# A change to a kernel

A Trainium2 kernel in raw Bass. Each change is traced through the code before it is run; then its result is given, and at the end why.

## The inputs

From the reference program:

~~~python
D_MODEL = 1024
BATCH = 1
SEQ = 256
DEPTH = 1
N_HEADS = 16
N_KV_GROUPS = 4
HEADS_PER_GROUP = N_HEADS // N_KV_GROUPS
D_QK = 96
D_V = 64
CMP_BLOCK = 32
CMP_STRIDE = 16
CMP_HIDDEN = 256
SLC_BLOCK = 64
SLC_TOPN = 16
SLC_QUERY_BLOCK = 64
WINDOW = 512
WIN_QUERY_BLOCK = 128
ATTN_SCALE = D_QK ** -0.5
FORCE_BONUS = 1e6
N_BUCKETS = 32
MAX_DISTANCE = 128
CONV_CHANNELS = D_MODEL
CONV_WIDTH = 31
PEER_HEADS = 8
PEER_NKEYS = 128
PEER_EXPERTS = PEER_NKEYS * PEER_NKEYS
PEER_DQ = 256
PEER_TOPK = 16
PEER_TOKEN_BLOCK = 128
Q_COLS = N_HEADS * D_QK
K_COLS = N_KV_GROUPS * D_QK
V_COLS = N_KV_GROUPS * D_V
NSA_GATE_COLS = 3 * N_HEADS
GLU_COLS = 2 * CONV_CHANNELS
MERGE_COLS = 2 * D_MODEL
IN_SPLITS = (Q_COLS, K_COLS, K_COLS, K_COLS, V_COLS, V_COLS, V_COLS, NSA_GATE_COLS, GLU_COLS, MERGE_COLS)
IN_COLS = sum(IN_SPLITS)
NORM_EPS = 1e-6
NEG_INF = -1e30
kernel_name = 'hybrid_nsa_conformer_peer_block'
~~~

The reference program's inputs, by name, type and shape:

~~~text
x: float32 [1, 256, 1024]
c: float32 [1, 1024]
w_ada: float32 [1, 1024, 6144]
b_ada: float32 [1, 6144]
g_pre_mix: float32 [1, 1024]
g_post_mix: float32 [1, 1024]
g_pre_ffn: float32 [1, 1024]
g_post_ffn: float32 [1, 1024]
rel_table: float32 [32, 16]
w_in: float32 [1, 1024, 7600]
cmp_w1k: float32 [1, 3072, 256]
cmp_w2k: float32 [1, 256, 96]
cmp_pos_k: float32 [1, 32, 96]
cmp_w1v: float32 [1, 2048, 256]
cmp_w2v: float32 [1, 256, 64]
cmp_pos_v: float32 [1, 32, 64]
w_attn_out: float32 [1, 1024, 1024]
conv_w: float32 [1, 31, 1, 1024]
conv_b: float32 [1, 1024]
conv_ln_g: float32 [1, 1024]
conv_ln_b: float32 [1, 1024]
w_conv_out: float32 [1, 1024, 1024]
w_out: float32 [1, 1024, 1024]
peer_wq: float32 [1, 1024, 2048]
peer_subkeys: float32 [1, 8, 2, 128, 128]
peer_u: float32 [1, 16384, 1024]
peer_v: float32 [1, 16384, 1024]
~~~

## The kernel

This version passes the check below. Parts that the changes do not touch are left out, as marked.

~~~python
from contextlib import ExitStack
import numpy as np
import concourse.bass as bass
from concourse import mybir
F32 = mybir.dt.float32
I32 = mybir.dt.int32
U32 = mybir.dt.uint32
ALU = mybir.AluOpType
ACT = mybir.ActivationFunctionType
AX = mybir.AxisListType.X
P = 128
D = 1024
DT = D // P
SEQ = 256
TT = SEQ // P
HEADS = 16
GROUPS = 4
REP = HEADS // GROUPS
DQK = 96
DV = 64
CMP_L = 32
CMP_ST = 16
NCMP = SEQ // CMP_ST - 1
NBLK = SEQ // CMP_ST
NFAR = (P - CMP_L) // CMP_ST + 1
NCG = GROUPS * NBLK - 1
HID = 256
SCALE = DQK ** -0.5
BUCKETS = 32
MAXDIST = 128
TAPS = 31
PADT = TAPS - 1
PH = 8
NK = 128
TOPK = 16
NE = PH * TOPK
REV = 2 * SEQ - 1
COPIES = 16
EPS = 1e-6
NEG = -1e30
RING = 8
ROUND = 8
CH = 4
CPT = NE // CH
HU = 1
SEG = HU * TOPK // CH
UNITS = TT * CPT // SEG
CO_FIRST = 2
CO_UNITS = [(j, ks) for j in range(CO_FIRST, DT)
            for ks in ((range(0, 4), range(4, 8)) if j % 3 == 1 else (range(0, 3), range(3, 6), range(6, 8)))]
CO_END = {n: j for n, (j, ks) in enumerate(CO_UNITS) if DT - 1 in ks}
T_GLU, T_MERGE, T_QUAD, T_VC, T_V, T_CO, T_AO, T_OUT, T_WQ, TILES = 0, 16, 32, 53, 55, 63, 71, 79, 87, 103
BLK = P - DQK
KAT = 8
EVACS = [1] * T_QUAD + [2] * (T_VC - T_QUAD) + [4] * (T_V - T_VC)
T_REV, T_W1 = 28, T_V
SOON, SLOTS, LATE = 12, 16, 84
ATTN_FREE, MERGED_FREE, HALF_FREE, OUT_FREE = 1, 6, 8, 10
STEPS = [(m, (0,)) for m in range(6)]
# ... lines 60 to 62 left out
SCORED = [[1 + min(i for i, (mm, ts) in enumerate(STEPS) if mm == m and t in ts) for m in range(2 * PH)]
          for t in range(TT)]
WQ_ORDER = [m for m, ts in STEPS if TT - 1 in ts]
DEEP = 4
LAST = 3
C_BADA, C_GPM, C_GOM, C_GPF, C_GOF, C_CB, C_LG, C_LB, C_CW = 0, 48, 56, 64, 72, 80, 88, 96, 104
NCOLS = C_CW + TAPS * DT
VHALF = (2 * GROUPS * DV + 3 * HEADS) // 2
def row_places():
    order, place, before, seen = list(range(SOON)), [], [], {}
    for n in range(TT * NE):
        if n == LATE:
            order = list(range(SOON, SLOTS)) + order
        s = order.pop(0)
        order.append(s)
        place.append(s)
        before.append(seen.get(s, (0, -1)))
        seen[s] = (before[n][0] + 1, n)
    return place, before
PLACE, BEFORE = row_places()
WQ_PLACES = tuple(range(RING + DT, RING + DT + 6))
def tile_places():
    place, turn, prior, last = [], [], [], {}
    for n in range(TILES):
        m = n - T_WQ
        s = n % RING if n < T_OUT else RING + n - T_OUT if m < 0 else WQ_PLACES[m % 6]
        place.append(s)
        prior.append(last.get(s, -1))
        turn.append(turn[prior[n]] + 1 if s in last else 2 if T_OUT <= n < T_WQ else 1)
        last[s] = n
    return place, turn, prior
SLOT, TURN, PRIOR = tile_places()
def used(n):
    return n + 1 if n < T_WQ else T_WQ + 1 + WQ_ORDER.index(n - T_WQ)
OUT_BANK = (2, 6)
MERGE_BANK = [4, 0, 1, 5] + [4, 5] * 2
MERGE_BANK_BEFORE = [max((q for q in range(n) if MERGE_BANK[q] == MERGE_BANK[n]), default=-1)
                     for n in range(TT * DT // 2)]
def landed(n):
    return 16 * (BEFORE[n][0] + 1)
def shares_of(c):
    return [(s, s + 1) for s in range(CH)] if c >= TT * CPT - LAST else [(0, CH)]
def shares_done(c):
    return c + (CH - 1) * max(0, c - (TT * CPT - LAST))
class Chain:
    def __init__(self, eng, sem):
        self.eng, self.sem, self.n, self.k = eng, sem, 0, 0
    def add(self, ins):
        ins.then_inc(self.sem, 1)
        self.k += 1
        return self.n + self.k
    def link(self, ins):
        self.eng.wait_ge(self.sem, self.add(ins))
    def enter(self, i, per):
        self.base, self.per = self.n + self.k, per
        self.n, self.k = self.base + i * per, 0
    def leave(self, times):
        assert self.k == self.per, self.k
        self.n, self.k = self.base + self.per * times, 0
def build(nc, a, out):
    ctx = ExitStack()
    with ctx:
        def sb(name, shape, dt=F32):
            return ctx.enter_context(nc.sbuf_tensor(name, shape, dt))
        def sem(name):
            return ctx.enter_context(nc.semaphore(name))
# ... lines 129 to 144 left out
        V = sb("V", [P, TT, 2 * GROUPS * DV])
# ... lines 146 to 152 left out
        h2 = sig[:, 8:16, :].rearrange("p a b -> p (a b)").rearrange("p (t d) -> p t d", t=TT)
# ... lines 154 to 160 left out
        rows = [sc[:, 2 * D:3 * D], sc[:, 3 * D:4 * D], sig[:, 12:16, :].rearrange("p a b -> p (a b)"),
                V[:, :, :].rearrange("p a b -> p (a b)")]
        query = qT[:, 0:4, :]
        h2T = qT[:, 4:12, :]
# ... lines 165 to 170 left out
        S = pair[:, :].rearrange("p (u b t) -> p u b t", u=4, b=2)
# ... lines 172 to 175 left out
        PT = arena[:, 4:8, :].rearrange("p a b -> p (a b)").rearrange("p (u k t) -> p u k t", u=2, t=512)
        scaled = [sc[:, 1024:2048], sc[:, 1024:2048]]
# ... lines 178 to 197 left out
        vec4 = sb("vec4", [P, 4, DT])
# ... lines 199 to 214 left out
        Z = sb("Z", [P, 2, 2])
# ... lines 216 to 224 left out
        rstd = sb("rstd", [P, 8])
        stdc = sb("stdc", [P, SEQ])
        parts = sb("parts", [P, 8])
        bias = sb("bias", [P, 4])
        EU = SEG * CH
# ... lines 230 to 245 left out
        pb = ctx.enter_context(nc.psum_tensor("pb", [P, 8, 512], F32))
# ... lines 247 to 257 left out
        v_sc, v_p, v_pc, a_o = sem("v_sc"), sem("v_p"), sem("v_pc"), sem("a_o")
# ... lines 259 to 262 left out
        p_tk, p_tv, w1v_in = sem("p_tk"), sem("p_tv"), sem("w1v_in")
        a_cexp, a_exp, a_pt, a_pct, a_h2T, a_q, a_wexp = (
            sem(n) for n in ("a_cexp", "a_exp", "a_pt", "a_pct", "a_h2T", "a_q", "a_wexp"))
        a_s = sem("a_s")
        a_turn, a_gl, a_dg = sem("a_turn"), sem("a_gl"), sem("a_dg")
        p_rev, p_xT, p_mean, p_var, p_hk, p_kc, p_hv, p_vc = (
            sem(n) for n in ("p_rev", "p_xT", "p_mean", "p_var", "p_hk", "p_kc",
                             "p_hv", "p_vc"))
        p_cs, p_s, p_t, p_ct, p_o, p_h2T, p_sc, p_out, p_q = (
            sem(n) for n in ("p_cs", "p_s", "p_t", "p_ct", "p_o", "p_h2T",
                             "p_sc", "p_out", "p_q"))
        v_chain, v_xs, v_hT, v_y, v_pos, v_sq, v_yn, v_zb = (
            sem(n) for n in ("v_chain", "v_xs", "v_hT", "v_y", "v_pos", "v_sq", "v_yn", "v_zb"))
        v_cs, v_csub, v_mx, v_m, v_x2, v_h2 = (
            sem(n) for n in ("v_cs", "v_csub", "v_mx", "v_m", "v_x2",
                             "v_h2"))
        v_idx, v_wsub, v_cf, v_out = sem("v_idx"), sem("v_wsub"), sem("v_cf"), sem("v_out")
        row_in = [sem(f"row_in{i}") for i in range(SLOTS)]
        v_dot, p_row_used = sem("v_dot"), sem("p_row_used")
        o_done = sem("o_done")
        v_vec, p_vec, a_vec, rows_out, rows_in = (sem(n) for n in ("v_vec", "p_vec", "a_vec", "rows_out", "rows_in"))
        v_ys, v_first, a_pack = sem("v_ys"), sem("v_first"), sem("a_pack")
        a_half, v_bias, v_hi = sem("a_half"), sem("v_bias"), sem("v_hi")
        rev_dram = nc.dram_tensor("rev_scratch", (HEADS, COPIES, REV), F32).ap()
        rows_dram = nc.dram_tensor("rows_scratch", (4 * DT, P), F32).ap()
        def group_of(gi):
            return divmod(gi, GROUPS)
        def evacuated(n):
            return sum(EVACS[:n + 1])
        def unit_keys(n):
            tt, g = group_of(n // REP)
            return tt, g * REP + n % REP, g, n % REP, P * (tt + 1)
        NU = TT * HEADS
        block = ctx.enter_context(nc.Block())
        @block.sync
        def _(sp):
# ... lines 299 to 311 left out
            def load(n):
                if PRIOR[n] >= 0:
                    sp.wait_ge(ring_used, used(PRIOR[n]))
                if n == T_OUT:
                    sp.wait_ge(v_mx, 2 * NU)
                if n == T_OUT + 4:
                    sp.wait_ge(p_o, GROUPS * TT)
                if n == T_WQ + 5:
                    sp.wait_ge(ring_used, T_WQ)
                sp.dma_start(tile_at[SLOT[n]], a["w_stream"][n]).then_inc(ring_in[SLOT[n]], 16)
# ... lines 322 to 376 left out
            def rows_load(v):
                g.dma_start(rows[v], rows_dram[v * DT:(v + 1) * DT].rearrange("j p -> (j p)").partition_broadcast(P)
                            ).then_inc(rows_in, 16)
# ... lines 380 to 411 left out
        def _(pe):
# ... lines 413 to 415 left out
            for j in range(DT):
# ... lines 417 to 419 left out
                if j % 2:
                    last.then_inc(p_xT, 1)
            def column_tile(bank, tile, src, ready=None, count=lambda k: k + 1):
                w = tile_at[SLOT[tile]]
                pe.wait_ge(ring_in[SLOT[tile]], 16 * TURN[tile])
                for k in range(DT):
                    if ready is not None:
                        pe.wait_ge(ready, count(k))
                    last = mm(pb[:, bank, 0:SEQ], w[:, k * P:(k + 1) * P], src[:, k, :],
                              start=(k == 0), stop=(k == DT - 1))
                last.then_inc(ring_used, 1)
            def projection(first, last):
                for n in range(first, last):
                    pe.wait_ge(a_evac, evacuated(n - (8 if n < 12 else 4)))
                    column_tile(n % 4, n, hT)
            pe.wait_ge(a_xh, 4)
# ... lines 436 to 447 left out
            def token_tile(k, tile, src, banks, width):
                w = ring[:, SLOT[tile], :]
                pe.wait_ge(ring_in[SLOT[tile]], 16 * TURN[tile])
                for t in range(TT):
                    for hf in range(2):
                        last = mm(pb[:, banks[t] + hf, 0:width], src[:, k, t * P:(t + 1) * P],
                                  w[:, hf * width:(hf + 1) * width], start=(k == 0), stop=(k == DT - 1))
                last.then_inc(ring_used, 1)
# ... lines 456 to 476 left out
            def hidden_transposed(u, bank):
                for hh in range(2):
                    last = nc.tensor.transpose(pb[:, bank, hh * 64:hh * 64 + NCG], htok[:, u, hh * P:(hh + 1) * P],
                                               ident[0:NCG, 0:NCG])
                return last
# ... lines 482 to 493 left out
            def conv_out(j, bank):
                column_tile(bank, T_CO + j, y, ready=None if j else a_z)
# ... lines 496 to 508 left out
            def cmp_scores(gi):
                tt, g = group_of(gi)
                if gi >= 3:
                    pe.wait_ge(a_o, 2 * (gi - 2))
                for hh in range(REP):
                    last = mm(pb[:, 6 + (gi + 1) % 2, hh * NCMP:(hh + 1) * NCMP], qT[0:DQK, g * REP + hh, tt * P:(tt + 1) * P],
                              kcT[:, g * NBLK:g * NBLK + NCMP], start=True, stop=True)
                last.then_inc(p_cs, 1)
            def cmp_transposes(gi):
                pe.wait_ge(v_pc, gi + 1)
                if gi >= 1:
                    pe.wait_ge(a_pct, gi)
                else:
                    pe.wait_ge(a_vc, 1)
                for hh in range(REP):
                    last = nc.tensor.transpose(pb[0:NCMP, 5, hh * P:(hh + 1) * P], Sc[:, hh, :], ident[:, :])
                last.then_inc(p_ct, 1)
            def scores(n):
                tt, h, g, hh, keys = unit_keys(n)
                if n >= 2:
                    pe.wait_ge(v_mx, 2 * (n - 1))
                mm(pb[:, n % 2, 0:2 * keys], qT[0:DQK, h, tt * P:(tt + 1) * P], kT[0:DQK, g, 1:3, 0:keys],
                   start=True, stop=True).then_inc(p_s, 1)
# ... lines 532 to 561 left out
            def attention_out_half(t, j):
                tile = T_AO + j
                if t == 0:
                    pe.wait_ge(ring_in[SLOT[tile]], 16 * TURN[tile])
                q, side = divmod(t * DT + j, 2)
                if side == 0 and MERGE_BANK_BEFORE[q] >= 0:
                    pe.wait_ge(v_m, MERGE_BANK_BEFORE[q] + 1)
                for k in range(DT):
                    last = mm(pb[:, MERGE_BANK[q], side * P:(side + 1) * P], tile_at[SLOT[tile]][:, k * P:(k + 1) * P],
                              hT[:, k, t * P:(t + 1) * P], start=(k == 0), stop=(k == DT - 1))
                last.then_inc(ring_used if t else p_ao, 1)
            def conv_pieces(n):
                j, ks = CO_UNITS[n] if n < len(CO_UNITS) else (DT, ())
                for k in ks:
                    if k == 0:
                        pe.wait_ge(ring_in[SLOT[T_CO + j]], 16 * TURN[T_CO + j])
                        pe.wait_ge(v_zb, j)
                    last = mm(pb[:, 4, 0:SEQ], ring[:, SLOT[T_CO + j], k * P:(k + 1) * P], y[:, k, :],
                              start=(k == 0), stop=(k == DT - 1))
                    if k == DT - 1:
                        last.then_inc(ring_used, 1)
# ... lines 583 to 608 left out
            def out_part(t, k, hfs=(0, 1)):
                tile = T_OUT + k
                if 0 in hfs:
                    pe.wait_ge(v_m, (t * DT + k) // 2 + 1)
                    if t == 0:
                        pe.wait_ge(ring_in[SLOT[tile]], 16 * TURN[tile])
                for hf in hfs:
                    last = mm(pb[:, OUT_BANK[t] + hf, :], y[:, k, t * P:(t + 1) * P],
                              tile_at[SLOT[tile]][:, hf * 512:(hf + 1) * 512], start=(k == 0), stop=(k == DT - 1))
                return last
            def h2_transposes(t):
                for j in range(DT):
                    if j % 4 == 0:
                        pe.wait_ge(v_h2, 3 if t else 1 + j // 4)
                    last = nc.tensor.transpose(pb[:, OUT_BANK[t] + j // 4, (j % 4) * P:(j % 4 + 1) * P],
                                               h2[:, t, j * P:(j + 1) * P], ident[:, :])
                    if j % 4 == 3:
                        last.then_inc(p_h2T, 1)
            def expert_chunk(c):
                t, i = divmod(c, CPT)
                for e in range(CH):
                    n = c * CH + e
                    pe.wait_ge(row_in[PLACE[n]], landed(n))
                    pe.wait_ge(a_dg, n + 1)
                    for hf in range(2):
                        last = mm(pb[:, 4 + 2 * t + hf, :], diag[:, c % DEEP, e, :],
                                  rowat[PLACE[n]][:, D + hf * 512:D + (hf + 1) * 512],
                                  start=(i == 0 and e == 0), stop=False, skip_group_check=True)
                    last.then_inc(p_row_used, 1)
            def subkey_scores(i):
                m, ts = STEPS[i]
                pe.wait_ge(a_q, i + 1)
                if i >= 2:
                    pe.wait_ge(a_s, i - 1)
                for t in ts:
                    last = mm(pb[:, 2 + i % 2, t * NK:(t + 1) * NK], query[:, i % 4, t * P:(t + 1) * P],
                              subk[:, m, :], start=True, stop=True)
                last.then_inc(p_sc, 1)
            def query_columns(i):
                m, ts = STEPS[i]
                if i >= 2:
                    pe.wait_ge(a_q, i - 1)
                if len(ts) == TT:
                    column_tile(i % 2, T_WQ + m, h2T)
                    return
                pe.wait_ge(ring_in[SLOT[T_WQ + m]], 16 * TURN[T_WQ + m])
                for k in range(DT):
                    if k % 4 == 0:
                        pe.wait_ge(a_h2T, 2 * ts[0] + k // 4 + 1)
                    last = mm(pb[:, i % 2, 0:P], tile_at[SLOT[T_WQ + m]][:, k * P:(k + 1) * P],
                              h2T[:, k, ts[0] * P:(ts[0] + 1) * P], start=(k == 0), stop=(k == DT - 1))
                last.then_inc(ring_used if ts[0] else p_q, 1)
            pe.wait_ge(a_pt, NU)
            for hf in range(2):
                for k in range(DT):
                    last = out_part(0, k, (hf,))
                last.then_inc(p_out, 1)
            pe.wait_ge(a_o, 2 * GROUPS * TT)
            for j in range(4):
                attention_out_half(1, j)
            h2_transposes(0)
            pe.wait_ge(sub_in, 16)
            query_columns(0)
            query_columns(1)
            subkey_scores(0)
            subkey_scores(1)
            for j in range(4, DT):
                attention_out_half(1, j)
            for k in range(4):
                out_part(1, k).then_inc(ring_used, 1)
            query_columns(2)
            query_columns(3)
            subkey_scores(2)
            subkey_scores(3)
            for k in range(4, DT):
                out_part(1, k).then_inc(ring_used, 1)
            query_columns(4)
            expert_chunk(0)
            query_columns(5)
            subkey_scores(4)
            subkey_scores(5)
            h2_transposes(1)
            pe.wait_ge(a_h2T, 4)
            query_columns(6)
            for c in range(1, TT * CPT):
                expert_chunk(c)
                if c + 5 < len(STEPS):
                    subkey_scores(c + 5)
                if c + 6 < len(STEPS):
                    query_columns(c + 6)
        @block.scalar
        def _(act):
            fn = nc.scalar.activation
            act.wait_ge(s_c, 16)
            fn(cact, cact, ACT.Silu).then_inc(a_c, 1)
# ... lines 704 to 707 left out
            act.wait_ge(a_ss, TT)
            fn(std[:, 0:TT], ss[:, 0:TT], ACT.Sqrt, scale=1.0 / D, bias=eps[:, :]).then_inc(a_std, 1)
            for b in range(4):
                act.wait_ge(p_xT, b + 1)
                fn(y[:, 2 * b:2 * b + 2, :], pb[:, 4 + b, :].rearrange("p (a t) -> p a t", a=2),
                   ACT.Copy).then_inc(a_xh, 1)
            def evac(n, dst, func):
                act.wait_ge(ring_used, max(n + 1, ROUND))
                fn(dst, pb[:, n if n < ROUND else n % 4, 0:SEQ], func).then_inc(a_evac, 1)
            for n in range(T_MERGE):
                j = n // 2
# ... lines 719 to 722 left out
                if n == 13:
                    act.wait_ge(p_rev, 1)
                    fn(revsb, pb[0:HEADS, 4, :], ACT.Copy, scale=1.0 / SCALE).then_inc(a_rev, 1)
            for n in range(T_MERGE, T_QUAD):
                evac(n, sig[:, n - T_MERGE, :], ACT.Sigmoid)
            def head_columns(quad, i):
                if quad < GROUPS:
                    return qT[:, quad * REP + i, :]
                return kT[:, i, quad - GROUPS, :]
# ... lines 732 to 754 left out
            act.wait_ge(p_var, 1)
            fn(stdc[:, :], pb[:, 4, SEQ:2 * SEQ], ACT.Sqrt, bias=eps[:, :]).then_inc(a_stdc, 1)
            fn(turned[:, :], eps[:, :], ACT.Gelu_apprx_tanh).then_inc(a_turn, 1)
            act.wait_ge(p_hk, 2)
# ... lines 759 to 763 left out
            for j in range(DT):
                fn(y[:, j, :], y[:, j, :], ACT.Silu, scale=cols[:, C_LG + j:C_LG + j + 1],
                   bias=cols[:, C_LB + j:C_LB + j + 1]).then_inc(a_z, 1)
            act.wait_ge(p_kc, 1)
            fn(kcT[:, :], pb[0:DQK, 6, 256:256 + NCG], ACT.Copy).then_inc(a_kc, 1)
# ... lines 769 to 775 left out
            def exps(n):
                tt, h, g, hh, keys = unit_keys(n)
                for b in range(2):
                    act.wait_ge(v_mx, 2 * n + b + 1)
                    fn(S[:, n % 4, b, 0:keys], S[:, n % 4, b, 0:keys], ACT.Exp, scale=-1.0, bias=nm[:, n % 2, b:b + 1],
                       accum_out=Z[:, n % 2, b:b + 1]).then_inc(a_exp, 1)
            def probabilities_out(n):
                tt, h, g, hh, keys = unit_keys(n)
                gi = n // REP
                act.wait_ge(p_t, n + 1)
                if gi >= 2 and hh == 0:
                    act.wait_ge(p_o, gi - 1)
                fn(PT[:, gi % 2, 0:2 * (tt + 1), hh * P:(hh + 1) * P],
                   pb[:, 2 + n % 2, 0:2 * P * (tt + 1)].rearrange("p (k t) -> p k t", t=P), ACT.Copy).then_inc(a_pt, 1)
            def attention_out(gi):
                tt, g = group_of(gi)
                act.wait_ge(p_o, gi + 1)
                o = pb[0:DV, 6 + gi % 2, :].rearrange("p (a b t) -> p a b t", b=2, t=P)
                for odd in range(2):
                    fn(hT[odd * DV:(odd + 1) * DV, 2 * g:2 * g + 2, tt * P:(tt + 1) * P], o[:, :, odd, :],
                       ACT.Copy).then_inc(a_o, 1)
            for n in range(NU + 2):
                gi = n // REP
                if n < NU:
                    exps(n)
                    if n % REP == 0:
                        act.wait_ge(v_csub, gi + 1)
                        fn(Sc[:, :, :], Sc[:, :, :], ACT.Exp, scale=SCALE).then_inc(a_cexp, 1)
                if n >= 2:
                    probabilities_out(n - 2)
# ... lines 806 to 815 left out
            def root(n, i, col):
                act.wait_ge(v_bias, n)
                act.wait_ge(a_ss, i)
                fn(std[:, col:col + 1], parts[:, 2 * n - 1:2 * n], ACT.Sqrt, scale=1.0 / D, bias=bias[:, n - 1:n]
                   ).then_inc(a_std, 1)
            def first_norms():
                for hf, done in enumerate((a_half, a_ss)):
                    act.wait_ge(p_out, hf + 1)
                    fn(junk[:, hf * 512:(hf + 1) * 512], pb[:, OUT_BANK[0] + hf, :], ACT.Square,
                       accum_out=parts[:, hf:hf + 1]).then_inc(done, 1)
                root(1, TT + 1, 2)
                for hf, done in enumerate((a_half, a_ss)):
                    act.wait_ge(v_x2, hf + 1)
                    fn(junk[:, hf * 512:(hf + 1) * 512], x[:, 0, hf * 512:(hf + 1) * 512], ACT.Square,
                       accum_out=parts[:, 2 + hf:3 + hf]).then_inc(done, 1)
                root(2, TT + 2, 4)
            def out_norm(t):
                act.wait_ge(ring_used, T_WQ)
                fn(squares[t], pb[:, OUT_BANK[t]:OUT_BANK[t] + 2, :].rearrange("p a b -> p (a b)"), ACT.Square,
                   accum_out=ss[:, 2 + t:3 + t]).then_inc(a_ss, 1)
                act.wait_ge(a_ss, TT + 2 * t + 1)
                fn(std[:, 2 + t:3 + t], ss[:, 2 + t:3 + t], ACT.Sqrt, scale=1.0 / D, bias=eps[:, :]).then_inc(a_std, 1)
            def ffn_norm(t):
                act.wait_ge(v_x2, t + 2)
                fn(squares[t], x[:, t, :], ACT.Square, accum_out=ss[:, 4 + t:5 + t]).then_inc(a_ss, 1)
                act.wait_ge(a_ss, TT + 2 * t + 2)
                fn(std[:, 4 + t:5 + t], ss[:, 4 + t:5 + t], ACT.Sqrt, scale=1.0 / D, bias=eps[:, :]).then_inc(a_std, 1)
            def h2_out(t):
                for b in range(2):
                    act.wait_ge(p_h2T, 2 * t + b + 1)
                    fn(h2T[:, 4 * b:4 * b + 4, t * P:(t + 1) * P], pb[:, OUT_BANK[t] + b, :].rearrange("p (a t) -> p a t", a=4),
                       ACT.Copy).then_inc(a_h2T, 1)
            def unit_exp(k):
                act.wait_ge(v_wsub, k + 1)
                fn(wgt[:, SEG * k:SEG * (k + 1), :], wgt[:, SEG * k:SEG * (k + 1), :], ACT.Exp).then_inc(a_wexp, 1)
            def gelu_next():
                fn(turned[:, :], eps[:, :], ACT.Gelu_apprx_tanh).then_inc(a_turn, 1)
            def coefficients(c):
                b = c % DEEP
                if c >= DEEP:
                    act.wait_ge(p_row_used, (c - DEEP + 1) * CH)
                for f, (lo, hi) in enumerate(shares_of(c)):
                    act.wait_ge(v_dot, c * CH + hi)
                    fn(gl[:, b, lo:hi], dot[:, b, lo:hi], ACT.Gelu_apprx_tanh).then_inc(a_gl, 1)
                    act.wait_ge(v_cf, shares_done(c) + f + 1)
                    for s in range(lo, hi):
                        fn(diag[:, b, s, :], ident[:, :], ACT.Copy, scale=cf[:, b, s:s + 1]).then_inc(a_dg, 1)
            def score_out(i):
                m, ts = STEPS[i]
                act.wait_ge(p_sc, i + 1)
                fn(ssb[:, ts[0]:ts[-1] + 1, m, :],
                   pb[:, 2 + i % 2, ts[0] * NK:(ts[-1] + 1) * NK].rearrange("p (t k) -> p t k", k=NK),
                   ACT.Copy).then_inc(a_s, 1)
            def query_out(i):
                m, ts = STEPS[i]
                if ts == (0,):
                    act.wait_ge(p_q, i + 1)
                else:
                    act.wait_ge(ring_used, used(T_WQ + m))
                fn(query[:, i % 4, ts[0] * P:(ts[-1] + 1) * P], pb[:, i % 2, 0:len(ts) * P], ACT.Copy).then_inc(a_q, 1)
            first_norms()
            h2_out(0)
            query_out(0)
            query_out(1)
            score_out(0)
            score_out(1)
            unit_exp(0)
            gelu_next()
            query_out(2)
            query_out(3)
            score_out(2)
            score_out(3)
            coefficients(0)
            fn(turned[:, :], eps[:, :], ACT.Sqrt).then_inc(a_turn, 1)
# ... lines 890 to 895 left out
            score_out(5)
            h2_out(1)
            def finish_tile(t):
                act.wait_ge(p_row_used, NE * (t + 1))
                for hf, done in enumerate((a_half, a_ss)):
                    if hf:
                        act.wait_ge(v_hi, t + 1)
                    fn(junk[:, hf * 512:(hf + 1) * 512], pb[:, 4 + 2 * t + hf, :], ACT.Square,
                       accum_out=parts[:, 4 + 2 * t + hf:5 + 2 * t + hf]).then_inc(done, 1)
                root(3 + t, 3 * TT + t + 1, 6 + t)
# ... lines 906 to 920 left out
        def _(dve):
            V_ = nc.vector
            ch = Chain(dve, v_chain)
            def ada_part(i, landed, n, w=adaw):
                for s in range(8):
                    dve.wait_ge(landed[s], n * 16 + 16)
                    V_.tensor_tensor_reduce(out=w[:, s, :], in0=w[:, s, :], in1=cact, scale=1.0, scalar=0.0,
                                            op0=ALU.mult, op1=ALU.add, accum_out=modst[:, s:s + 1]
                                            ).then_inc(ada_used, 1)
                dve.wait_ge(ada_used, i * 8 + 8)
                ch.link(V_.tensor_tensor(mod[:, bass.ds(i * 8, 8)], modst[:, :], cols[:, bass.ds(i * 8 + C_BADA, 8)], ALU.add))
# ... lines 932 to 936 left out
            for t in range(TT):
                V_.tensor_scalar(xs[:, t, :], x[:, t, :], rstd[:, t:t + 1], None, ALU.mult).then_inc(v_xs, 1)
            dve.wait_ge(s_cols, 16)
            ch.link(V_.tensor_scalar(scale1[:, :], cols[:, C_BADA + DT:C_BADA + 2 * DT], 1.0, None, ALU.add))
# ... lines 941 to 957 left out
            with dve.Fori(0, 2) as r:
# ... lines 959 to 965 left out
                for k in range(TAPS):
                    for jj in range(4):
# ... lines 968 to 972 left out
                        else:
                            dve.wait_ge(v_chain, n - 3 + (jj if k == TAPS - 1 else 0))
                            ins = V_.scalar_tensor_tensor(out=y[:, j, :], in0=upad[:, j, k:k + SEQ], scalar=w,
                                                          in1=y[:, j, :], op0=ALU.mult, op1=ALU.add)
# ... lines 977 to 984 left out
            ada_part(5, ada_more, 3)
            V_.tensor_tensor(vec4[:, 0, :], mod[:, 16:24], cols[:, C_GOM:C_GOM + DT], ALU.mult).then_inc(v_vec, 1)
            V_.scalar_tensor_tensor(out=vec4[:, 1, :], in0=mod[:, 32:40], scalar=1.0,
                                    in1=cols[:, C_GPF:C_GPF + DT], op0=ALU.add, op1=ALU.mult).then_inc(v_vec, 1)
            V_.tensor_copy(vec4[:, 2, :], mod[:, 24:32]).then_inc(v_vec, 1)
            V_.tensor_tensor(vec4[:, 3, :], mod[:, 40:48], cols[:, C_GOF:C_GOF + DT], ALU.mult).then_inc(v_vec, 1)
            V_.tensor_reduce(tmp[:, 0:SEQ], y[:, :, :].rearrange("p j t -> p t j"), AX, ALU.add).then_inc(v_ys, 1)
            dve.wait_ge(p_mean, 1)
# ... lines 993 to 1000 left out
            def blocks(v):
                return v.rearrange("p (c l) -> p c l", l=CMP_ST)
# ... lines 1003 to 1019 left out
            def conv_merged(j):
                dve.wait_ge(ring_used, T_CO + j + 1)
                V_.tensor_tensor(upad[:, j, 0:SEQ], pb[:, 2 + j if j < CO_FIRST else 4, 0:SEQ], sig[:, DT + j, :],
                                 ALU.mult).then_inc(v_zb, 1)
            for j in range(CO_FIRST):
                conv_merged(j)
            def bias_landed(half):
                dve.wait_ge(tb_in[half], 16 * (P // COPIES))
                hs = slice(half * HEADS // 2, (half + 1) * HEADS // 2)
                for tt, n in ((0, NFAR), (1, NCMP)):
                    o = P - tt * P + CMP_L - 1
                    last = ch.add(V_.tensor_copy(tbc[:, tt, hs, 0:n], tb[:, hs, o:o + (n - 1) * CMP_ST + 1:CMP_ST]))
                dve.wait_ge(v_chain, last)
            dve.wait_ge(g_rowok, 2)
            bias_landed(0)
            def cmp_logits(gi):
                tt, g = group_of(gi)
                dve.wait_ge(p_cs, gi + 1)
                if gi >= 1:
                    dve.wait_ge(p_ct, gi)
                V_.tensor_tensor(Sc[:, :, :], pb[:, 6 + (gi + 1) % 2, 0:REP * NCMP].rearrange("p (h n) -> p h n", h=REP),
                                 tbc[:, tt, g * REP:(g + 1) * REP, :], ALU.add).then_inc(v_cs, 1)
                dve.wait_ge(v_cs, gi + 1)
                ch.link(V_.tensor_reduce(nmc[:, :], Sc[:, :, :], AX, ALU.max))
                V_.tensor_tensor(Sc[:, :, :], Sc[:, :, :], nmc[:, :].unsqueeze(2).broadcast_to((P, REP, NCMP)),
                                 ALU.subtract).then_inc(v_csub, 1)
            def logits(n):
                tt, h, g, hh, keys = unit_keys(n)
                dve.wait_ge(p_s, n + 1)
                if n >= 4:
                    dve.wait_ge(p_t, n - 3)
                for b in range(2):
                    V_.tensor_tensor_reduce(out=S[:, n % 4, b, 0:keys], in0=pb[:, n % 2, b * keys:(b + 1) * keys],
                                            in1=tb[:, h, SEQ - keys:SEQ], scale=-SCALE, scalar=-NEG * 4.0,
                                            op0=ALU.add, op1=ALU.min, accum_out=nm[:, n % 2, b:b + 1]).then_inc(v_mx, 1)
            def shares(n):
                tt, h, g, hh, keys = unit_keys(n)
                dve.wait_ge(a_exp, 2 * (n + 1))
                return ch.add(V_.reciprocal(rz[:, n % 2, :], Z[:, n % 2, :]))
            def gated(n, ready):
                tt, h, g, hh, keys = unit_keys(n)
                dve.wait_ge(v_chain, ready)
                for b in range(2):
                    V_.tensor_scalar(S[:, n % 4, b, 0:keys], S[:, n % 4, b, 0:keys], rz[:, n % 2, b:b + 1],
                                     gates[:, tt, 1 + b, h:h + 1], ALU.mult, ALU.mult).then_inc(v_p, 1)
            def cmp_gated(gi):
                tt, g = group_of(gi)
                dve.wait_ge(a_cexp, gi + 1)
                ch.link(V_.tensor_reduce(Zc[:, :], Sc[:, :, :], AX, ALU.add))
                ch.link(V_.reciprocal(rzc[:, :], Zc[:, :]))
                ch.link(V_.tensor_tensor(coefc[:, :], rzc[:, :], gates[:, tt, 0, g * REP:(g + 1) * REP], ALU.mult))
                V_.tensor_tensor(Sc[:, :, :], Sc[:, :, :], coefc[:, :].unsqueeze(2).broadcast_to((P, REP, NCMP)),
                                 ALU.mult).then_inc(v_pc, 1)
            for n in range(NU + 2):
# ... lines 1074 to 1084 left out
                if n in CO_END:
                    conv_merged(CO_END[n])
            def merged(q):
                t, js = q // (DT // 2), slice(2 * (q % (DT // 2)), 2 * (q % (DT // 2)) + 2)
                if t:
                    dve.wait_ge(ring_used, T_AO + js.stop)
                else:
                    dve.wait_ge(p_ao, js.stop)
                ts = slice(t * P, (t + 1) * P)
                m = stdc[:, :].rearrange("p (j t) -> p j t", j=2)
                ch.link(V_.tensor_tensor(m, pb[:, MERGE_BANK[q], 0:2 * P].rearrange("p (j t) -> p j t", j=2),
                                         sig[:, js, ts], ALU.mult))
                V_.tensor_tensor(y[:, js, ts], m, upad[:, js, ts], ALU.add).then_inc(v_m, 1)
                dve.wait_ge(v_m, q + 1)
            for q in range(DT // 2):
                merged(q)
            def root_bias(n):
                dve.wait_ge(a_half, n)
                V_.tensor_scalar(bias[:, n - 1:n], parts[:, 2 * n - 2:2 * n - 1], 1.0 / D, EPS, ALU.mult, ALU.add
                                 ).then_inc(v_bias, 1)
            def first_norms():
                root_bias(1)
                cs = [slice(hf * 512, (hf + 1) * 512) for hf in range(2)]
                for hf in range(2):
                    if hf:
                        dve.wait_ge(a_ss, TT + 1)
                    V_.tensor_tensor(scaled[0][:, cs[hf]], pb[:, OUT_BANK[0] + hf, :], rows[0][:, cs[hf]], ALU.mult
                                     ).then_inc(v_sc, 1)
                dve.wait_ge(v_sc, 2)
                dve.wait_ge(a_std, 2)
                ch.link(V_.reciprocal(rstd[:, 2:3], std[:, 2:3]))
                for hf in range(2):
                    V_.scalar_tensor_tensor(out=x[:, 0, cs[hf]], in0=scaled[0][:, cs[hf]], scalar=rstd[:, 2:3],
                                            in1=x[:, 0, cs[hf]], op0=ALU.mult, op1=ALU.add).then_inc(v_x2, 1)
                root_bias(2)
                dve.wait_ge(v_x2, 2)
                V_.tensor_tensor(scaled[0], x[:, 0, :], rows[1], ALU.mult).then_inc(v_sc, 1)
                dve.wait_ge(v_sc, 3)
                dve.wait_ge(a_std, 3)
                ch.link(V_.reciprocal(rstd[:, 4:5], std[:, 4:5]))
                for hf in range(2):
                    V_.scalar_tensor_tensor(out=h2[:, 0, cs[hf]], in0=scaled[0][:, cs[hf]], scalar=rstd[:, 4:5],
                                            in1=rows[2][:, cs[hf]], op0=ALU.mult, op1=ALU.add).then_inc(v_h2, 1)
                dve.wait_ge(v_h2, 2)
            def token_norms(t):
                dve.wait_ge(a_ss, TT + 2 * t + 1)
                V_.tensor_tensor(scaled[t], pb[:, OUT_BANK[t]:OUT_BANK[t] + 2, :].rearrange("p a b -> p (a b)"), rows[0],
                                 ALU.mult).then_inc(v_sc, 1)
                dve.wait_ge(v_sc, 2 * t + 2)
                dve.wait_ge(a_std, 2 * t + 2)
                ch.link(V_.reciprocal(rstd[:, 2 + t:3 + t], std[:, 2 + t:3 + t]))
                V_.scalar_tensor_tensor(out=x[:, t, :], in0=scaled[t], scalar=rstd[:, 2 + t:3 + t], in1=x[:, t, :],
                                        op0=ALU.mult, op1=ALU.add).then_inc(v_x2, 1)
                dve.wait_ge(v_x2, t + 2)
                V_.tensor_tensor(scaled[t], x[:, t, :], rows[1], ALU.mult).then_inc(v_sc, 1)
                dve.wait_ge(v_sc, 2 * t + 3)
                dve.wait_ge(a_std, 2 * t + 3)
                ch.link(V_.reciprocal(rstd[:, 4 + t:5 + t], std[:, 4 + t:5 + t]))
                V_.scalar_tensor_tensor(out=h2[:, t, :], in0=scaled[t], scalar=rstd[:, 4 + t:5 + t], in1=rows[2],
                                        op0=ALU.mult, op1=ALU.add).then_inc(v_h2, 1)
                dve.wait_ge(v_h2, t + 2)
            dve.wait_ge(rows_in, 48)
            first_norms()
            merged(DT // 2)
            merged(DT // 2 + 1)
            def top16(n_rows, src, work, vals, idxs):
                for m in range(n_rows):
                    n = ch.add(V_.max(vals(m)[:, 0:8], src(m)))
                dve.wait_ge(v_chain, n)
                for m in range(n_rows):
                    ch.add(V_.max_index(idxs(m)[:, 0:8], vals(m)[:, 0:8], src(m)))
                    n = ch.add(V_.match_replace(work(m), vals(m)[:, 0:8], src(m), -3.0e38))
                dve.wait_ge(v_chain, n)
                for m in range(n_rows):
                    n = ch.add(V_.max(vals(m)[:, 8:16], work(m)))
                dve.wait_ge(v_chain, n)
                for m in range(n_rows):
                    n = ch.add(V_.max_index(idxs(m)[:, 8:16], vals(m)[:, 8:16], work(m)))
                dve.wait_ge(v_chain, n)
# ... lines 1164 to 1195 left out
            def weights(k):
                return wgt[:, SEG * k:SEG * (k + 1), :].rearrange("p a b -> p (a b)").rearrange(
                    "p (h k) -> p h k", h=HU)
            def softmax_sum(k):
                w = weights(k)
                dve.wait_ge(a_wexp, k + 1)
                ch.link(V_.tensor_reduce(wsum[:, :], w, AX, ALU.add))
                ch.link(V_.reciprocal(wsum[:, :], wsum[:, :]))
                ch.link(V_.tensor_tensor(w, w, wsum[:, :].unsqueeze(2).broadcast_to((P, HU, TOPK)), ALU.mult))
            def expert_dots(c, between=lambda s: None):
                k, b = divmod(c, SEG)
                if b == 0:
# ... lines 1208 to 1223 left out
            def decode(lo, shift, mask, one, n, width):
                ps = slice(lo, lo + n)
                ch.add(V_.tensor_single_scalar(pa[:, 0, ps], p16[:, ps], shift, ALU.logical_shift_right))
                ch.link(V_.tensor_single_scalar(pa[:, 1, ps], p16[:, ps], mask, ALU.bitwise_and))
                ch.link(V_.tensor_copy(paf[:, :, ps], pa[:, :, ps]))
                ch.link(V_.tensor_tensor(one, iota16[:, 0:width].unsqueeze(1).unsqueeze(1).broadcast_to((P, 2, n, width)),
                                         paf[:, :, ps].unsqueeze(3).broadcast_to((P, 2, n, width)), ALU.is_equal))
                ch.link(V_.tensor_tensor(one, one, i16f[:, :, 0:width].unsqueeze(2).broadcast_to((P, 2, n, width)),
                                         ALU.mult))
                ch.link(V_.tensor_reduce(e12[:, :, ps], one, AX, ALU.add))
                V_.scalar_tensor_tensor(out=idx[:, 0:SEG, :].rearrange("p a b -> p (a b)")[:, ps],
                                        in0=e12[:, 0, ps], scalar=float(NK), in1=e12[:, 1, ps],
                                        op0=ALU.mult, op1=ALU.add).then_inc(v_idx if lo else v_first, 1)
            def first_unit():
                dve.wait_ge(a_s, max(SCORED[0][0:2 * HU]))
                for m in range(2):
                    n = ch.add(V_.max(v16[:, m, 0:8], ssb[:, 0, m, :]))
                dve.wait_ge(v_chain, n)
                n = ch.add(V_.tensor_tensor(sub, v16[:, 0, 0:8].unsqueeze(2).broadcast_to((P, 8, 8)),
                                            v16[:, 1, 0:8].unsqueeze(1).broadcast_to((P, 8, 8)), ALU.add))
                for m in range(2):
                    k = ch.add(V_.max_index(i16[:, m, 0:8], v16[:, m, 0:8], ssb[:, 0, m, :]))
                dve.wait_ge(v_chain, n)
                ch.link(V_.tensor_copy(block8[:, :].rearrange("p (a b) -> p a b", a=8), sub))
                ch.link(V_.max(t16[:, 0, 0:8], block8[:, :]))
                ch.add(V_.max_index(p16[:, 0:8], t16[:, 0, 0:8], block8[:, :]))
                ch.link(V_.tensor_copy(i16f[:, :, 0:8], i16[:, :, 0:8]))
                decode(0, 3, 7, eights, 8, 8)
                dve.wait_ge(v_first, 1)
                n = ch.add(V_.match_replace(block8[:, :], t16[:, 0, 0:8], block8[:, :], -3.0e38))
                for m in range(2):
                    k = ch.add(V_.match_replace(sworks[0][:, m, :], v16[:, m, 0:8], ssb[:, 0, m, :], -3.0e38))
                dve.wait_ge(v_chain, k)
                for m in range(2):
                    k = ch.add(V_.max(v16[:, m, 8:16], sworks[0][:, m, :]))
                dve.wait_ge(v_chain, k)
                for m in range(2):
                    k = ch.add(V_.max_index(i16[:, m, 8:16], v16[:, m, 8:16], sworks[0][:, m, :]))
                whole = cands[0][:, 0, :].rearrange("p (a b) -> p a b", a=TOPK)
                ch.link(V_.tensor_tensor(whole, v16[:, 0, :].unsqueeze(2).broadcast_to((P, TOPK, TOPK)),
                                        v16[:, 1, :].unsqueeze(1).broadcast_to((P, TOPK, TOPK)), ALU.add))
                ch.link(V_.tensor_copy(i16f[:, :, 8:16], i16[:, :, 8:16]))
# ... lines 1266 to 1274 left out
            def finish_tile(t):
                dve.wait_ge(rows_in, 64)
                dve.wait_ge(p_row_used, NE * (t + 1))
                V_.tensor_tensor(scaled[1][:, 512:D], pb[:, 5 + 2 * t, :], rows[3][:, 512:D], ALU.mult).then_inc(v_hi, 1)
                root_bias(3 + t)
                ch.link(V_.tensor_tensor(scaled[1][:, 0:512], pb[:, 4 + 2 * t, :], rows[3][:, 0:512], ALU.mult))
# ... lines 1281 to 1283 left out
                for hf in range(2):
                    cs = slice(hf * 512, (hf + 1) * 512)
                    V_.scalar_tensor_tensor(out=x[:, t, cs], in0=scaled[1][:, cs], scalar=rstd[:, 6 + t:7 + t],
                                            in1=x[:, t, cs], op0=ALU.mult, op1=ALU.add).then_inc(v_out, 1)
                dve.wait_ge(v_out, 2 * (t + 1))
            first_unit()
# ... lines 1290 to 1302 left out
def bucket(dist):
    exact = BUCKETS // 2
    nf = np.maximum(dist, 1).astype(np.float32)
    big = exact + (np.log(nf / np.float32(exact)) / np.float32(np.log(MAXDIST / exact)) * np.float32(BUCKETS - exact)).astype(np.int32)
    b = np.where(dist < exact, dist, np.minimum(big, BUCKETS - 1))
    return np.where(dist < 0, BUCKETS, b)
def onehot(dist):
    return (bucket(dist)[None] == np.arange(BUCKETS + 1).reshape((-1,) + (1,) * dist.ndim)).astype(np.float32)
def column_tiles(w, width):
    n = w.shape[1] // width
    t = np.zeros((n, P, DT, P), w.dtype)
    t[:, :, :, 0:width] = w.reshape(DT, P, n, width).transpose(2, 1, 0, 3)
    return t.reshape(n, P, D)
def rows128(v):
    return np.concatenate([v, np.zeros((P - v.shape[0],) + v.shape[1:], v.dtype)], axis=0)
def kernel(**inputs):
# ... lines 1319 to 1339 left out
    def col(v):
        return v.reshape(-1, P).T
# ... lines 1342 to 1365 left out
    for name, v in arrays.items():
        v = np.ascontiguousarray(v)
        feed[f"in_{name}"] = v
        aps[name] = nc.dram_tensor(f"in_{name}", v.shape, mybir.dt.from_np(v.dtype), kind="ExternalInput").ap()
    o = nc.dram_tensor("out_y", (SEQ, D), F32, kind="ExternalOutput").ap()
# ... lines 1371 to 1374 left out
~~~

## The check

Each version is built for the chip and then run in the instruction-level simulator with its race detector on. The run must end, and the outputs must be finite and agree with the reference within bounds. A version can fail by a data race, a semaphore race, a deadlock, NaN or inf, wrong values, a read of memory that it has not written, or a refusal by the build. The simulator fills memory that was never written with NaN and refuses most reads of bytes that still belong to an earlier tile.

## Change 1, to the kernel above

~~~diff
--- before.py
+++ after.py
@@ -283,6 +283,7 @@
         v_vec, p_vec, a_vec, rows_out, rows_in = (sem(n) for n in ("v_vec", "p_vec", "a_vec", "rows_out", "rows_in"))
         v_ys, v_first, a_pack = sem("v_ys"), sem("v_first"), sem("a_pack")
         a_half, v_bias, v_hi = sem("a_half"), sem("v_bias"), sem("v_hi")
+        v_h2T = sem("v_h2T")
         rev_dram = nc.dram_tensor("rev_scratch", (HEADS, COPIES, REV), F32).ap()
         rows_dram = nc.dram_tensor("rows_scratch", (4 * DT, P), F32).ap()
         def group_of(gi):
@@ -619,7 +620,7 @@
             def h2_transposes(t):
                 for j in range(DT):
                     if j % 4 == 0:
-                        pe.wait_ge(v_h2, 3 if t else 1 + j // 4)
+                        pe.wait_ge(v_h2, 4 if t else 1 + j // 4)
                     last = nc.tensor.transpose(pb[:, OUT_BANK[t] + j // 4, (j % 4) * P:(j % 4 + 1) * P],
                                                h2[:, t, j * P:(j + 1) * P], ident[:, :])
                     if j % 4 == 3:
@@ -653,8 +654,10 @@
                     return
                 pe.wait_ge(ring_in[SLOT[T_WQ + m]], 16 * TURN[T_WQ + m])
                 for k in range(DT):
-                    if k % 4 == 0:
-                        pe.wait_ge(a_h2T, 2 * ts[0] + k // 4 + 1)
+                    if ts[0] and k % 4 == 0:
+                        pe.wait_ge(a_h2T, DT // 2 + k // 4 + 1)
+                    elif ts[0] == 0:
+                        pe.wait_ge(a_h2T if k >= 4 else v_h2T, k % 4 + 1)
                     last = mm(pb[:, i % 2, 0:P], tile_at[SLOT[T_WQ + m]][:, k * P:(k + 1) * P],
                               h2T[:, k, ts[0] * P:(ts[0] + 1) * P], start=(k == 0), stop=(k == DT - 1))
                 last.then_inc(ring_used if ts[0] else p_q, 1)
@@ -664,7 +667,7 @@
                     last = out_part(0, k, (hf,))
                 last.then_inc(p_out, 1)
             pe.wait_ge(a_o, 2 * GROUPS * TT)
-            for j in range(4):
+            for j in range(3):
                 attention_out_half(1, j)
             h2_transposes(0)
             pe.wait_ge(sub_in, 16)
@@ -672,7 +675,7 @@
             query_columns(1)
             subkey_scores(0)
             subkey_scores(1)
-            for j in range(4, DT):
+            for j in range(3, DT):
                 attention_out_half(1, j)
             for k in range(4):
                 out_part(1, k).then_inc(ring_used, 1)
@@ -688,7 +691,7 @@
             subkey_scores(4)
             subkey_scores(5)
             h2_transposes(1)
-            pe.wait_ge(a_h2T, 4)
+            pe.wait_ge(a_h2T, DT // 2 + 2)
             query_columns(6)
             for c in range(1, TT * CPT):
                 expert_chunk(c)
@@ -840,6 +843,11 @@
                 fn(squares[t], x[:, t, :], ACT.Square, accum_out=ss[:, 4 + t:5 + t]).then_inc(a_ss, 1)
                 act.wait_ge(a_ss, TT + 2 * t + 2)
                 fn(std[:, 4 + t:5 + t], ss[:, 4 + t:5 + t], ACT.Sqrt, scale=1.0 / D, bias=eps[:, :]).then_inc(a_std, 1)
+            def first_h2_out():
+                act.wait_ge(p_h2T, 2)
+                for j in range(DT // 2, DT):
+                    fn(h2T[:, j, 0:P], pb[:, OUT_BANK[0] + 1, (j % 4) * P:(j % 4 + 1) * P], ACT.Identity,
+                       scale=vec4[:, 1, j:j + 1], bias=vec4[:, 2, j:j + 1]).then_inc(a_h2T, 1)
             def h2_out(t):
                 for b in range(2):
                     act.wait_ge(p_h2T, 2 * t + b + 1)
@@ -874,7 +882,7 @@
                     act.wait_ge(ring_used, used(T_WQ + m))
                 fn(query[:, i % 4, ts[0] * P:(ts[-1] + 1) * P], pb[:, i % 2, 0:len(ts) * P], ACT.Copy).then_inc(a_q, 1)
             first_norms()
-            h2_out(0)
+            first_h2_out()
             query_out(0)
             query_out(1)
             score_out(0)
@@ -1118,35 +1126,39 @@
                                             in1=x[:, 0, cs[hf]], op0=ALU.mult, op1=ALU.add).then_inc(v_x2, 1)
                 root_bias(2)
                 dve.wait_ge(v_x2, 2)
-                V_.tensor_tensor(scaled[0], x[:, 0, :], rows[1], ALU.mult).then_inc(v_sc, 1)
-                dve.wait_ge(v_sc, 3)
                 dve.wait_ge(a_std, 3)
                 ch.link(V_.reciprocal(rstd[:, 4:5], std[:, 4:5]))
                 for hf in range(2):
-                    V_.scalar_tensor_tensor(out=h2[:, 0, cs[hf]], in0=scaled[0][:, cs[hf]], scalar=rstd[:, 4:5],
-                                            in1=rows[2][:, cs[hf]], op0=ALU.mult, op1=ALU.add).then_inc(v_h2, 1)
+                    V_.tensor_scalar(h2[:, 0, cs[hf]], x[:, 0, cs[hf]], rstd[:, 4:5], None, ALU.mult).then_inc(v_h2, 1)
+                dve.wait_ge(p_h2T, 1)
+                for j in range(DT // 2):
+                    V_.tensor_scalar(h2T[:, j, 0:P], pb[:, OUT_BANK[0], j * P:(j + 1) * P],
+                                     vec4[:, 1, j:j + 1], vec4[:, 2, j:j + 1], ALU.mult, ALU.add).then_inc(v_h2T, 1)
+            def first_h2():
                 dve.wait_ge(v_h2, 2)
+                ch.link(V_.tensor_tensor(h2[:, 0, :], h2[:, 0, :], rows[1], ALU.mult))
+                V_.tensor_tensor(h2[:, 0, :], h2[:, 0, :], rows[2], ALU.add).then_inc(v_h2, 1)
+                dve.wait_ge(v_h2, 3)
             def token_norms(t):
                 dve.wait_ge(a_ss, TT + 2 * t + 1)
                 V_.tensor_tensor(scaled[t], pb[:, OUT_BANK[t]:OUT_BANK[t] + 2, :].rearrange("p a b -> p (a b)"), rows[0],
                                  ALU.mult).then_inc(v_sc, 1)
-                dve.wait_ge(v_sc, 2 * t + 2)
+                dve.wait_ge(v_sc, 2 * t + 1)
                 dve.wait_ge(a_std, 2 * t + 2)
                 ch.link(V_.reciprocal(rstd[:, 2 + t:3 + t], std[:, 2 + t:3 + t]))
                 V_.scalar_tensor_tensor(out=x[:, t, :], in0=scaled[t], scalar=rstd[:, 2 + t:3 + t], in1=x[:, t, :],
                                         op0=ALU.mult, op1=ALU.add).then_inc(v_x2, 1)
                 dve.wait_ge(v_x2, t + 2)
                 V_.tensor_tensor(scaled[t], x[:, t, :], rows[1], ALU.mult).then_inc(v_sc, 1)
-                dve.wait_ge(v_sc, 2 * t + 3)
+                dve.wait_ge(v_sc, 2 * t + 2)
                 dve.wait_ge(a_std, 2 * t + 3)
                 ch.link(V_.reciprocal(rstd[:, 4 + t:5 + t], std[:, 4 + t:5 + t]))
                 V_.scalar_tensor_tensor(out=h2[:, t, :], in0=scaled[t], scalar=rstd[:, 4 + t:5 + t], in1=rows[2],
                                         op0=ALU.mult, op1=ALU.add).then_inc(v_h2, 1)
-                dve.wait_ge(v_h2, t + 2)
+                dve.wait_ge(v_h2, t + 3)
             dve.wait_ge(rows_in, 48)
             first_norms()
             merged(DT // 2)
-            merged(DT // 2 + 1)
             def top16(n_rows, src, work, vals, idxs):
                 for m in range(n_rows):
                     n = ch.add(V_.max(vals(m)[:, 0:8], src(m)))
@@ -1250,6 +1262,8 @@
                 ch.link(V_.tensor_copy(i16f[:, :, 0:8], i16[:, :, 0:8]))
                 decode(0, 3, 7, eights, 8, 8)
                 dve.wait_ge(v_first, 1)
+                merged(DT // 2 + 1)
+                first_h2()
                 n = ch.add(V_.match_replace(block8[:, :], t16[:, 0, 0:8], block8[:, :], -3.0e38))
                 for m in range(2):
                     k = ch.add(V_.match_replace(sworks[0][:, m, :], v16[:, m, 0:8], ssb[:, 0, m, :], -3.0e38))
~~~

### Trace

1. Hunks in order.
 - New semaphore `v_h2T`.
 - `h2_transposes(1)` waits `v_h2` 4, was 3.
 - `query_columns` with `ts == (0,)` waits `v_h2T` for k 0..3 and `a_h2T` for k 4..7; with `ts[0] == 1` it waits 5 and 6.
 - PE: three, not four, `attention_out_half(1, j)` before `h2_transposes(0)`. `query_columns(6)` waits `a_h2T` 6.
 - ACT: `first_h2_out` replaces `h2_out(0)`; it reads bank 3 and `vec4` and writes `h2T[:, 4:8, 0:P]`.
 - DVE `first_norms`: h2 becomes x times rstd; DVE evacuates bank 2 to `h2T[:, 0:4, 0:P]`. `first_h2` completes h2 later. The `v_sc` and `v_h2` counts in `token_norms` shift. `merged(5)` moves into `first_unit`.

2. Is the arithmetic the same? The old h2 was x·rows[1]·rstd + rows[2]. `rows_load(v)` flattens rows v·8+j with "j p -> (j p)", so rows[1][j·128+p] belongs to `vec4[p, 1, j]` and rows[2] to `vec4[p, 2, j]`. The transpose puts feature j·128+p on partition p. `scale=vec4[:, 1, j:j+1]` and `bias=vec4[:, 2, j:j+1]` therefore give the same column. `first_h2` multiplies by rows[1] and adds rows[2] in token layout. Values agree up to rounding. The line that packs `vec4` to DRAM is left out, but the names and strides fit.

3. Are the `vec4` reads ordered after its writes? DVE passes `dve.wait_ge(rows_in, 48)` before `first_norms`; those rows are made from `vec4`, so its four writes are complete. ACT waits `p_h2T` 2, which PE raises after `v_h2` 2, which follows that same wait. `vec4` is a tensor of its own and no printed line rewrites it.

4. Operands. DVE reads one PSUM input with two fp32 [P,1] scalars and writes SBUF. ACT `Identity` takes a pointer scale and a pointer bias from PSUM; the Trainium skill's ScalarE page describes exactly that affine, and identity is among its functions. Both are legal.

5. DVE first_norms by hand. `v_sc` reaches 2 and `v_x2` 2. The removed waits were for `v_sc` 3, which guarded the second write of `scaled[0]`, now gone. `dve.wait_ge(v_x2, 2)` stands before h2 reads x, `a_std` 3 before the reciprocal, and `ch.link` covers `rstd`. Two h2 halves give `v_h2` 1 and 2. PE transposes j=0..3 into bank 2 after `v_h2` 1, then j=4..7 into bank 3 after 2. Were both banks drained? DVE's reads are behind `v_sc` 2; ACT's squares precede `root(1)`, whose `a_std` 2 DVE has waited for.

6. Bank collisions. DVE reads bank 2 after `p_h2T` 1, while PE writes bank 3; ACT reads bank 3 only after `p_h2T` 2. Next PE users: `query_columns(0)` uses bank 0, (1) bank 1, `subkey_scores(0)` bank 2, (1) bank 3. Before subkey_scores(0), `query_columns(0)` has waited `v_h2T` 1,2,3,4 and `a_h2T` 1,2,3,4 (k=3: k%4+1=4; k=7: 4). Thus both drains are finished.

7. Banks 0 and 1 held merges q=1 and q=2. `attention_out_half(1, 2)` has q=5, bank 5, previous q=3, so it waits `v_m` 4. Is that wait lost by cutting the loop at 3? No: j=2 is still inside, so banks 0 and 1 are free before the query columns.

8. `h2T` lies in `qT[:, 4:12, :]`, read earlier by PE score matmuls. DVE writes after `p_h2T` 1, and PE completes its matmuls in program order, so those reads are over. DVE and ACT write disjoint j; `h2_out(1)` writes columns 128..255.

9. Counts of `a_h2T`: four from `first_h2_out`, two from `h2_out(1)`, total 6. Single t=1 steps wait 4+1 and 4+2; the wait before `query_columns(6)` is `DT // 2 + 2` = 6. Steps that use both halves run after it.

10. Deadlock over the moved merge? PE reaches j=0 (bank 4, `v_m` 1), j=1, j=2 (`v_m` 4), all met by `merged(0..3)`. Then h2 transposes need DVE's first_norms, which needs only `p_out` results and `p_h2T` 1. `merged(4)` waits `ring_used` 71+2=73, reached at j=1. `first_unit` waits `a_s` for steps 0 and 1, which is 2. That needs `score_out(1)`, `subkey_scores(1)`, `query_columns(1)`: none waits `v_m` 6. PE then runs j=3, raising `ring_used` to 75; j=4, q=6, bank 4, waits `v_m` 5, met; j=6, q=7, bank 5, waits `v_m` 6 from `merged(5)`. DVE reaches `merged(5)` after `v_first`, waits `ring_used` T_AO+4=75, met by j=3. No cycle.

11. ACT meanwhile goes to `unit_exp(0)`, waiting `v_wsub` 1 from DVE after `first_unit`'s selection. DVE between needs only PE's j=3 and no ACT step beyond `score_out(1)`. PE's `query_columns(2)` waits `a_q` 1, already raised. `out_part(1, 2)` waits `v_m` 6, `out_part(1, 4)` waits 7: order of merges is unchanged.

12. Does `load` suffer? `T_WQ+5` waits `ring_used` 87, needed only by `query_columns(5)`, after the out parts. Tiles 0..4 of WQ have no prior. The later j=3 increment blocks nothing needed earlier. The `sub_in` load's waits are left out.

13. Does `first_h2` overwrite h2 while PE transposes it? DVE has waited only `p_h2T` 1 directly. But `a_s` 2 follows `p_sc` 2, after every transpose of tile 0 on PE. The first product is linked through `v_chain`, the add raises `v_h2` to 3, and DVE waits 3. Expert dots come after `first_unit` and so see the final h2.

14. Does rows[2] survive? It shares sig 12:16 with `h2[:, 1, :]`. That is written only in `token_norms(1)`, on DVE later, from rows[2] itself. rows[1] is needed there too, so both are still live when `first_h2` runs.

15. `token_norms(1)`: `v_sc` becomes 3 after the first product, wait 2+1=3; then 4, wait 4. Its h2 write raises `v_h2` to 4; DVE waits 1+3=4 and PE waits 4. Exact. Any further `v_sc` or `v_h2` wait in left-out lines cannot be checked.

16. Does the moved `merged(5)` hit reused memory? It reads bank 5, sig 2:4 and upad 2:4 and writes stdc and y. After `v_first` gathers may start; whether an early row slot overlies upad is in left-out lines. The printed rows that need upad 4..7 for merges 6 and 7 are still live then, and a 2048-word row could not fit beside them in upad. `first_unit` scratch aliases are left out; `merged(6)` and `merged(7)` come later than `merged(5)` and use stdc and y also.

17. Weighing. The riskiest new access is the overwrite of `h2[:, 0, :]` in `first_h2`; it is closed by `first_unit`'s `a_s` wait. The reuse of bank 2 by `subkey_scores(0)` is closed by the `v_h2T` waits up to 4. All changed counts come out exact, and no cycle appears. The remaining doubt is in aliases and waits on lines left out. The forecast is a pass.

Verdict before the run: it passes the check (chance of passing: 82 in 100).

### Result

The version passed the check.

## Why change 1 passed

A near version failed with a data race:

~~~text
PsumBankConflict: PSUM bank conflict (core 0): Activation READ(pb) and the earlier DVE READ(pb) both use PSUM bank 2, partitions 0-31, and nothing orders them: the earlier instruction is DVE instruction #714 and engine Activation is only synchronized with DVE instructions through #711.
[cut]
~~~

From that version to this one:

~~~diff
--- before.py
+++ after.py
@@ -658,5 +658,5 @@
                         pe.wait_ge(a_h2T, DT // 2 + k // 4 + 1)
                     elif ts[0] == 0:
-                        pe.wait_ge(a_h2T if k % 2 else v_h2T, k // 2 + 1)
+                        pe.wait_ge(a_h2T if k >= 4 else v_h2T, k % 4 + 1)
                     last = mm(pb[:, i % 2, 0:P], tile_at[SLOT[T_WQ + m]][:, k * P:(k + 1) * P],
                               h2T[:, k, ts[0] * P:(ts[0] + 1) * P], start=(k == 0), stop=(k == DT - 1))
@@ -845,7 +845,7 @@
                 fn(std[:, 4 + t:5 + t], ss[:, 4 + t:5 + t], ACT.Sqrt, scale=1.0 / D, bias=eps[:, :]).then_inc(a_std, 1)
             def first_h2_out():
-                for j in range(1, DT, 2):
-                    act.wait_ge(p_h2T, j // 4 + 1)
-                    fn(h2T[:, j, 0:P], pb[:, OUT_BANK[0] + j // 4, (j % 4) * P:(j % 4 + 1) * P], ACT.Identity,
+                act.wait_ge(p_h2T, 2)
+                for j in range(DT // 2, DT):
+                    fn(h2T[:, j, 0:P], pb[:, OUT_BANK[0] + 1, (j % 4) * P:(j % 4 + 1) * P], ACT.Identity,
                        scale=vec4[:, 1, j:j + 1], bias=vec4[:, 2, j:j + 1]).then_inc(a_h2T, 1)
             def h2_out(t):
@@ -1131,7 +1131,7 @@
                 for hf in range(2):
                     V_.tensor_scalar(h2[:, 0, cs[hf]], x[:, 0, cs[hf]], rstd[:, 4:5], None, ALU.mult).then_inc(v_h2, 1)
-                for j in range(0, DT, 2):
-                    dve.wait_ge(p_h2T, j // 4 + 1)
-                    V_.tensor_scalar(h2T[:, j, 0:P], pb[:, OUT_BANK[0] + j // 4, (j % 4) * P:(j % 4 + 1) * P],
+                dve.wait_ge(p_h2T, 1)
+                for j in range(DT // 2):
+                    V_.tensor_scalar(h2T[:, j, 0:P], pb[:, OUT_BANK[0], j * P:(j + 1) * P],
                                      vec4[:, 1, j:j + 1], vec4[:, 2, j:j + 1], ALU.mult, ALU.add).then_inc(v_h2T, 1)
             def first_h2():
~~~

The most fragile place is the draining of tile 0's transposes, now done by two engines. DVE waits `p_h2T` 1 and reads only `pb[:, OUT_BANK[0], ...]`, bank 2. ACT waits `p_h2T` 2 and reads only `OUT_BANK[0] + 1`, bank 3. Nothing orders the two drains, and nothing needs to.

The rule is in the Trainium skill's PSUM page: two engines must not access one bank and quadrant at once, reads against reads included. The message enforces the same rule.

In the near version the columns were split by parity. From `OUT_BANK[0] + j // 4`, DVE took j=0, 2 and ACT took j=1, 3 in bank 2, each behind only `p_h2T` 1. The message reports exactly that: an Activation read and an earlier DVE read of `pb`, bank 2, with DVE instruction #714 beyond the #711 ACT had synchronized with. The pair is one of DVE's drains and one of ACT's in that bank: the lines that differ change only these drains and the waits that match them, and the version with them passed. Bank 3 had the same overlap with j=4..7; that failure is not shown.

Later use of both banks is ordered too. Before `subkey_scores(0)` overwrites bank 2, `query_columns(0)` waits `v_h2T` 1 to 4 and `a_h2T` 1 to 4, so all eight drains are complete.

On a chip. No chip run of this version is shown, and a pass in the simulator leaves that open.

The trace in hindsight. The forecast was right. Step 6 decided it: DVE on bank 2, ACT on bank 3, and both drains finished before the banks are reused.

Step 12 is false where it says "needed only by `query_columns(5)`". `SCORED` takes a minimum over steps for every m and both t, so a later step must read tile 5's columns for t=1, and later loads queue behind that wait. The order is still safe: the value 87 is reached by the last `out_part(1, k)`.

Step 16's claim that a row "could not fit beside them in upad" is a guess, since the declaration is left out. Step 9's "Steps that use both halves run after it" holds as long as the left-out lines only append to `STEPS`: the six printed steps are `(0,)`, and every later `query_columns` call follows the wait for `a_h2T` 6. The pass settles, for the simulator, the doubts on aliases and unseen waits.

To carry over. When a change splits the draining of PSUM between ScalarE and VectorE, list the bank each instruction reads: the split must follow banks (or quadrants), or a semaphore must order the reads, even though neither engine writes there.
